# A change to a kernel

A Trainium2 kernel in raw Bass for eight cores. Each change is traced through the code before it is run; then its result is given, and at the end why.

## The inputs

From the reference program:

~~~python
D_MODEL = 1024
BATCH = 8
SEQ = 2048
DEPTH = 2
RET_HEADS = 4
RET_DK = D_MODEL // RET_HEADS
RET_DV = 2 * RET_DK
RET_CHUNK = 128
ROPE_BASE = 10000.0
HGRN_HEADS = 8
HGRN_DK = D_MODEL // HGRN_HEADS
HGRN_DV = D_MODEL // HGRN_HEADS
HGRN_CHUNK = 64
LB_FLOOR = 1e-30
FNET_GROUPS = 4
FNET_WIDTH = D_MODEL
FNET_GROUP_DIM = FNET_WIDTH // FNET_GROUPS
D_FF = 2816
CONV_W = 3
N_BRANCH = 3
EPS = 1e-6
RET_QK_W = RET_HEADS * RET_DK
RET_V_W = RET_HEADS * RET_DV
HGRN_K_W = HGRN_HEADS * HGRN_DK
HGRN_V_W = HGRN_HEADS * HGRN_DV
D_IN = 2 * RET_QK_W + 2 * RET_V_W + 3 * HGRN_K_W + 2 * HGRN_V_W + FNET_WIDTH + N_BRANCH * D_MODEL
def setup_inputs(seed: int = 0) -> dict:
    key = jax.random.key(seed)
    ks = jax.random.split(key, 14)
    f32 = jnp.float32
    def nrm(k, shape, fan_in):
        return jax.random.normal(k, shape, f32) * (fan_in ** -0.5)
    x = jax.random.normal(ks[0], (BATCH, SEQ, D_MODEL), f32)
    positions = jnp.tile(jnp.arange(SEQ, dtype=jnp.int32)[None, :], (BATCH, 1))
    norm_w = 1.0 + 0.05 * jax.random.normal(ks[1], (DEPTH, 4, D_MODEL), f32)
    w_in = nrm(ks[2], (DEPTH, D_MODEL, D_IN), D_MODEL)
    hgrn_lb_logits = jax.random.normal(ks[3], (2, DEPTH, HGRN_K_W), f32)
    hgrn_norm_w = 1.0 + 0.05 * jax.random.normal(ks[4], (DEPTH, HGRN_DV), f32)
    w_ret_o = nrm(ks[5], (DEPTH, RET_V_W, D_MODEL), RET_V_W)
    w_hgrn_o = nrm(ks[6], (DEPTH, HGRN_V_W, D_MODEL), HGRN_V_W)
    w_fnet = nrm(ks[7], (DEPTH, FNET_WIDTH, D_MODEL), FNET_WIDTH)
    w_out = nrm(ks[8], (DEPTH, D_MODEL, D_MODEL), D_MODEL)
    w_up = nrm(ks[9], (DEPTH, D_MODEL, 2 * D_FF), D_MODEL)
    conv_w = nrm(ks[10], (DEPTH, CONV_W, 2 * D_FF), CONV_W)
    conv_b = 0.01 * jax.random.normal(ks[11], (DEPTH, 2 * D_FF), f32)
    w_down = nrm(ks[12], (DEPTH, D_FF, D_MODEL), D_FF)
    return {"x": x, "positions": positions, "norm_w": norm_w, "w_in": w_in,
            "hgrn_lb_logits": hgrn_lb_logits, "hgrn_norm_w": hgrn_norm_w,
            "w_ret_o": w_ret_o, "w_hgrn_o": w_hgrn_o, "w_fnet": w_fnet, "w_out": w_out,
            "w_up": w_up, "conv_w": conv_w, "conv_b": conv_b, "w_down": w_down}
~~~

## The kernel

This version passes the check below. Parts that the changes do not touch are left out, as marked.

~~~python
import contextlib
import numpy as np
import concourse.bass as bass
import concourse.mybir as mybir
from concourse.bass_utils import run_bass_kernel_spmd
F32 = mybir.dt.float32
BF16 = mybir.dt.bfloat16
I32 = mybir.dt.int32
AF = mybir.ActivationFunctionType
ALU = mybir.AluOpType
D = 1024
S = 2048
DEPTH = 2
DFF = 2816
DIN = 15360
NT = 16
NG = 4
EPSV = 1e-6
C_RQ, C_RK, C_RV, C_RG, C_HQ, C_HZF, C_HZB, C_HI, C_HG, C_FU, C_GA = 0, 1024, 2048, 4096, 6144, 7168, 8192, 9216, 10240, 11264, 12288
# ... lines 20 to 26 left out
NPRM = 388
# ... lines 28 to 30 left out
class Steps:
    def __init__(self, sem, known, names):
        self.sem, self.known, self.names, self.n = sem, known, names, 0
    def step(self, *name):
        self.n += 1
        self.names[name] = self.n
        return self.sem, 1
    def here(self, *name):
        self.names[name] = self.n
    def after(self, *name):
        return self.sem, (self.known[name] if self.known else 1)
    def mine(self):
        return self.sem, self.n
class Ring:
    def __init__(self, tiles, sems):
        self.tiles, self.sems, self.k = tiles, sems, 0
    def load(self):
        self.k += 1
        return self.sems[(self.k - 1) % len(self.sems)], 16
    def tile(self, k):
        return self.tiles[k % len(self.tiles)]
    def landed(self, k):
        return self.sems[k % len(self.sems)], 16 * (k // len(self.sems) + 1)
def program(nc, known, names, nlayers):
    dx = nc.dram_tensor("x", [S, D], F32, kind="ExternalInput").ap()
    dpos = nc.dram_tensor("pos", [1, S], I32, kind="ExternalInput").ap()
    dnw = nc.dram_tensor("norm_w", [DEPTH * 4, D], F32, kind="ExternalInput").ap()
    dwin = nc.dram_tensor("w_in", [DEPTH, D, DIN], F32, kind="ExternalInput").ap()
    dwro = nc.dram_tensor("w_ret_o", [DEPTH, 2048, D], F32, kind="ExternalInput").ap()
    dwho = nc.dram_tensor("w_hgrn_o", [DEPTH, D, D], F32, kind="ExternalInput").ap()
    dwfn = nc.dram_tensor("w_fnet", [DEPTH, D, D], F32, kind="ExternalInput").ap()
    dwout = nc.dram_tensor("w_out", [DEPTH, D, D], F32, kind="ExternalInput").ap()
    dwup = nc.dram_tensor("w_up", [DEPTH, D, 2 * DFF], F32, kind="ExternalInput").ap()
    dwdn = nc.dram_tensor("w_down", [DEPTH, DFF, D], F32, kind="ExternalInput").ap()
# ... lines 65 to 71 stand in the diff
    es = contextlib.ExitStack()
    def sem(name):
        return es.enter_context(nc.semaphore(name))
    pe = Steps(sem("pe_done"), known and known["pe"], names["pe"])
    act = Steps(sem("act_done"), known and known["act"], names["act"])
    dve = Steps(sem("dve_done"), known and known["dve"], names["dve"])
    def tile(name, off, shape, dt):
        n = 1
        for d in shape:
            n *= d
        assert off % 4 == 0 and SB0 + off + n * (2 if dt == BF16 else 4) <= SB_END, (name, off, shape)
        t = nc.alloc_sbuf_tensor_at(name, [128, n], dt, offset=SB0 + off)[:]
        if len(shape) > 1:
            ax = " ".join("d%d" % i for i in range(len(shape)))
            t = t.rearrange("p (%s) -> p %s" % (ax, ax), **{"d%d" % i: shape[i] for i in range(len(shape) - 1)})
        return t
    class Map:
        def __init__(self, off):
            self.off = off
        def __call__(self, name, shape, dt):
            n = 2 if dt == BF16 else 4
            for d in shape:
                n *= d
# ... lines 95 to 101 stand in the diff
    def wcols(w, c0, n):
        return w.rearrange("(c p) n -> p c n", p=128)[:, :, c0:c0 + n]
    def rows(d):
        return d.rearrange("(t p) d -> p t d", p=128)
    def four(t):
        return t.rearrange("p (a b) -> p a b", a=4)
    m = Map(0)
    ident = m("ident", [128], BF16)
    onesb = m("onesb", [128], BF16)
    maskf = m("maskf", [128], I32)
    maskb = m("maskb", [128], I32)
    epsb = m("epsb", [1], F32)
    prm = m("prm", [NPRM], F32)
    hp = m("hp", [3, 2, 8], F32)
    cst32 = m("cst32", [512], F32)
    assert m.off <= 6144
    XNT_B = 6144
    MRG_B = XNT_B + 32768
    POOL_B = MRG_B + 65536
    xnT = tile("xnT", XNT_B, [8, S], BF16)
    merged = tile("merged", MRG_B, [8, S], F32)
    m = Map(POOL_B)
    n_nwb = m("n_nwb", [D], F32)
    n_xb = [m("n_xb%d" % i, [D], F32) for i in range(4)]
    n_junk = m("n_junk", [D], F32)
    n_xnb = [m("n_xnb%d" % i, [8, 128], BF16) for i in range(4)]
    n_sc = m("n_sc", [4, 4], F32)
    m = Map(POOL_B)
    r_pi = m("r_pi", [S], I32)
    r_pf = m("r_pf", [S], F32)
    r_u1 = m("r_u1", [S], F32)
    r_cos = m("r_cos", [S], F32)
    r_sin = m("r_sin", [S], F32)
    m = Map(POOL_B)
    r_qT = m("r_qT", [2, S], BF16)
    r_kT = m("r_kT", [2, S], BF16)
# ... lines 138 to 149 left out
    ra = m.off
# ... lines 151 to 154 left out
    r_wro = tile("r_wro", ra + 8192, [4, D], BF16)
    r_wga = Ring([tile("r_wga%d" % i, ra + 2048 * i, [8, 128], BF16) for i in range(4)], [sem("r_wga_in%d" % i) for i in range(4)])
    m = Map(POOL_B)
    h_e0 = m("h_e0", [2, 8], F32)
    h_e1 = m("h_e1", [2, 8], F32)
    h_hoT = m("h_hoT", [8, S], BF16)
    h_q = [m("h_q%d" % d, [S], BF16) for d in range(2)]
    h_k = [m("h_k%d" % d, [S], BF16) for d in range(2)]
    h_V = m("h_V", [NT, 128], BF16)
    h_Sbf = [m("h_Sbf%d" % d, [NT, 128], BF16) for d in range(2)]
    h_gate = m("h_gate", [S], BF16)
# ... lines 166 to 170 left out
    htmp = m.off
    h_q32 = m("h_q32", [512], F32)
    h_sgq = m("h_sgq", [512], F32)
    h_SG = [m("h_SG%d" % d, [512], F32) for d in range(2)]
    h_K = [m("h_K%d" % d, [512], F32) for d in range(2)]
    h_B = [m("h_B%d" % d, [512], F32) for d in range(2)]
    h_D = [m("h_D%d" % d, [512], F32) for d in range(2)]
    h_td = [m("h_td%d" % d, [4], F32) for d in range(2)]
    hend = m.off
    m = Map(htmp)
    h_kTt = [m("h_kTt%d" % d, [NT, 128], BF16) for d in range(2)]
    h_rstd = m("h_rstd", [512], F32)
    h_tq = m("h_tq", [512], F32)
    h_sqb = m("h_sqb", [512], BF16)
# ... lines 185 to 205 stand in the diff
    o_yb = [m("o_yb%d" % i, [D], F32) for i in range(4)]
    o_sc = m("o_sc", [4, 8], F32)
    o_mb = [m("o_mb%d" % i, [8, 128], BF16) for i in range(2)]
    o_w = m("o_w", [8, D], BF16)
    u_actT = tile("u_actT", MRG_B, [22, S], BF16)
    m = Map(MRG_B + 22 * S * 2)
    u_wdn = m("u_wdn", [22, D], BF16)
    uend = m.off
    u_raw = [m("u_raw%d" % i, [S + 2], F32) for i in range(2)]
    u_hc = [m("u_hc%d" % i, [S], F32) for i in range(2)]
    u_w = Ring([m("u_w%d" % i, [8, 128], BF16) for i in range(2)], [sem("u_w_in%d" % i) for i in range(2)])
    m = Map(uend)
    d_nwb = m("d_nwb", [D], F32)
    d_xb = [m("d_xb%d" % i, [D], F32) for i in range(3)]
    d_yb = [m("d_yb%d" % i, [D], F32) for i in range(3)]
    d_sc = m("d_sc", [3, 8], F32)
    cst_in, prm_in = Ring([cst32], [sem("cst_in")]), Ring([prm], [sem("prm_in")])
    nwb_in = Ring([None], [sem("nwb_in")])
# ... lines 224 to 230 stand in the diff
    d_st = Ring(d_yb, [sem("d_st%d" % i) for i in range(3)])
    def x_of(l):
        return rows(dx) if l == 0 else rows(dxs)
    def nk(l, ni):
        return 2 * l + (1 if ni else 0)
    def before_norm(l, ni):
        return ("o", l) if ni else ("u", l - 1)
    def norm_sp(e, l, ni):
        w = before_norm(l, ni)
        if w[1] >= 0:
            e.wait_ge(*dve.after("end", *w))
            ring = o_st if ni else d_st
            for i in range(min(len(ring.sems), ring.k)):
                e.wait_ge(*ring.landed(ring.k - 1 - i))
        e.dma_start(out=n_nwb, in_=dnw[l * 4 + ni:l * 4 + ni + 1, :].partition_broadcast(128)).then_inc(*nwb_in.load())
        src = rows(dxs) if ni else x_of(l)
        for t in range(NT):
            if t >= 4:
                e.wait_ge(*dve.after("xn", l, ni, t - 4))
            e.dma_start(out=n_xb[t % 4], in_=src[:, t, :]).then_inc(*nx_in.load())
    def norm_act(e, l, ni):
# ... lines 252 to 255 left out
        k0 = nk(l, ni) * NT
        def square(t):
            i = t % 4
            e.wait_ge(*act.mine())
            e.activation(out=n_junk, in_=n_xb[i], func=AF.Square, accum_out=n_sc[:, i, 0:1])._wait_ge(*nx_in.landed(k0 + t)).then_inc(*act.step("sq", l, ni, t))
            e.activation(out=n_sc[:, i, 1:2], in_=n_sc[:, i, 0:1], func=AF.Sqrt, scale=1.0 / D, bias=epsb)._wait_ge(*act.mine()).then_inc(*act.step("ms", l, ni, t))
        square(0)
        square(1)
        for t in range(NT):
            if t + 2 < NT:
                square(t + 2)
            e.activation(out=xnT[:, :, t * 128:(t + 1) * 128], in_=psb, func=AF.Copy)._wait_ge(*pe.after("tr", l, ni, t)).then_inc(*act.step("xnT", l, ni, t))
        act.here("end", "n", l, ni)
    def norm_dve(e, l, ni):
        e.wait_ge(*nwb_in.landed(4 * l + (2 if ni else 0)))
# ... lines 271 to 274 left out
        for t in range(NT):
# ... lines 276 to 279 left out
            e.scalar_tensor_tensor(out=n_xnb[i].rearrange("p a b -> p (a b)"), in0=n_xb[i], scalar=n_sc[:, i, 2:3], in1=n_nwb, op0=ALU.mult, op1=ALU.mult)._wait_ge(*dve.mine()).then_inc(*dve.step("xn", l, ni, t))
        dve.here("end", "n", l, ni)
    def norm_pe(e, l, ni):
# ... lines 283 to 286 left out
        for t in range(NT):
            if t >= 1:
                e.wait_ge(*act.after("xnT", l, ni, t - 1))
# ... lines 290 to 295 left out
    def ret_sp(e, l):
        e.wait_ge(*dve.after("end", "n", l, 0))
        e.dma_start(out=r_pi, in_=dpos[0:1, :].partition_broadcast(128)).then_inc(*pos_in.load())
    def ret_pool(e, l):
        e.wait_ge(*dve.after("end", "n", l, 0))
        for h in range(4):
            if h > 0:
                e.wait_ge(*pe.after("g", l, h - 1, 3, 3))
            e.dma_start(out=r_wq, in_=wcols(dwin[l], C_RQ + h * 256, 256)).then_inc(*wqk_in.load())
            e.dma_start(out=r_wk, in_=wcols(dwin[l], C_RK + h * 256, 256)).then_inc(wqk_in.sems[0], 16)
            if h > 0:
                e.wait_ge(*pe.after("y", l, h - 1, 3, 7))
            e.dma_start(out=r_wv, in_=wcols(dwin[l], C_RV + h * 512, 512)).then_inc(*wv_in.load())
            e.dma_start(out=r_mask, in_=dmask[h, :, :]).then_inc(*mask_in.load())
            e.wait_ge(*pe.after("qk", l, h, 1, 3))
            e.dma_start(out=r_wg, in_=wcols(dwin[l], C_RG + h * 512, 512)).then_inc(*wg_in.load())
# ... lines 312 to 318 left out
    def ret_pe(e, l):
        e.wait_ge(*act.after("end", "n", l, 0))
        for h in range(4):
# ... lines 322 to 350 left out
            for g in range(NG):
                gs = slice(g * 512, (g + 1) * 512)
# ... lines 353 to 427 left out
    def ret_dve(e, l):
# ... lines 429 to 432 left out
        e.tensor_tensor(out=r_pf, in0=r_u1, in1=r_pf, op=ALU.subtract)._wait_ge(*dve.mine()).then_inc(*dve.step("ang", l, 0))
        e.tensor_scalar(out=r_u1, in0=r_u1, scalar1=0.25, scalar2=None, op0=ALU.add)._wait_ge(*dve.mine()).then_inc(*dve.step("u2", l))
        e.wait_ge(*dve.mine())
        e.tensor_scalar(out=r_pf, in0=r_u1, scalar1=MAGIC, scalar2=MAGIC, op0=ALU.add, op1=ALU.subtract)._wait_ge(*act.after("sin", l)).then_inc(*dve.step("rnd2", l))
        e.tensor_tensor(out=r_pf, in0=r_u1, in1=r_pf, op=ALU.subtract)._wait_ge(*dve.mine()).then_inc(*dve.step("ang", l, 1))
        e.wait_ge(*act.after("cos", l))
        for h in range(4):
            if h > 0:
                e.wait_ge(*pe.after("sc", l, h - 1, 3, 15))
            for i in range(2):
                dst = (r_qT, r_kT)[i]
                for g in range(NG):
                    gs = slice(g * 512, (g + 1) * 512)
# ... lines 446 to 456 left out
            for g in range(NG):
                gs = slice(g * 512, (g + 1) * 512)
                for j in range(NT):
                    off = 1920 - 128 * j + 512 * g
# ... lines 461 to 472 left out
        for c in range(8):
            for g in range(NG):
                gs = slice(g * 512, (g + 1) * 512)
# ... lines 476 to 508 left out
    def hgrn_pe(e, l):
        e.wait_ge(*act.after("end", "r", l))
        e.wait_ge(*dve.after("end", "r", l))
        for h in range(8):
# ... lines 513 to 550 left out
            def scores(c):
                c0 = c * 128
                ab = bank4(6 + c % 2)
# ... lines 554 to 559 left out
            for c in range(NT):
                g = c // 4
                cs = slice(c * 128, (c + 1) * 128)
# ... lines 563 to 566 left out
                ob = bank4(g % 2)[:, c % 4, :]
# ... lines 568 to 586 left out
        for c in range(8):
# ... lines 588 to 590 left out
            for g in range(NG):
                gs = slice(g * 512, (g + 1) * 512)
# ... lines 593 to 601 left out
    def hgrn_act(e, l):
# ... lines 603 to 608 left out
        for h in range(8):
            for g in range(NG):
                gs = slice(g * 512, (g + 1) * 512)
# ... lines 612 to 654 left out
        for c in range(8):
            for g in range(NG):
# ... lines 657 to 659 left out
                e.activation(out=h_sgt, in_=ps[2 + g % 2], func=AF.Sigmoid)._wait_ge(*pe.after("hga", l, c, g)).then_inc(*act.step("hsga", l, c, g))
        act.here("end", "h", l)
    def hgrn_dve(e, l):
# ... lines 663 to 667 left out
        else:
            e.tensor_tensor(out=h_e0, in0=h_e0, in1=h_e1, op=ALU.add)._wait_ge(*act.after("e1", l)).then_inc(*dve.step("esum", l))
            e.reciprocal(out=h_e0, in_=h_e0)._wait_ge(*dve.mine()).then_inc(*dve.step("erec", l))
            e.tensor_tensor(out=hp[:, 0, :, :], in0=h_e1, in1=h_e0, op=ALU.mult)._wait_ge(*dve.mine()).then_inc(*dve.step("lb", l))
        e.tensor_scalar(out=hp[:, 1, :, :], in0=hp[:, 0, :, :], scalar1=-1.0, scalar2=1.0, op0=ALU.mult, op1=ALU.add)._wait_ge(*dve.mine()).then_inc(*dve.step("lb1", l))
        e.tensor_scalar(out=hp[:, 2, :, :], in0=hp[:, 1, :, :], scalar1=-1.0, scalar2=None, op0=ALU.mult)._wait_ge(*dve.mine()).then_inc(*dve.step("hp", l))
# ... lines 674 to 680 left out
        for h in range(8):
            if h > 0:
                e.wait_ge(*pe.after("o", l, h - 1, NT - 1))
            for g in range(NG):
                gs = slice(g * 512, (g + 1) * 512)
                bb = (g % 2) * 4
                e.wait_ge(*dve.mine())
                e.tensor_tensor(out=h_q32, in0=ps[bb], in1=h_sgq, op=ALU.mult)._wait_ge(*act.after("s3", l, h, g)).then_inc(*dve.step("hq32", l, h, g))
                e.tensor_tensor(out=h_gate[:, gs], in0=ps[bb + 3], in1=h_D[0], op=ALU.mult).then_inc(*dve.step("hgate", l, h, g))
                for d in range(2):
                    e.tensor_scalar(out=h_K[d], in0=h_SG[d], scalar1=hp[:, 2, d, h:h + 1], scalar2=hp[:, 1, d, h:h + 1], op0=ALU.mult, op1=ALU.add).then_inc(*dve.step("hK", l, h, g, d))
                for d in range(2):
                    e.tensor_tensor_scan(out=h_B[d], data0=h_rmk, data1=h_SG[d], initial=0.0, op0=ALU.mult, op1=ALU.add)._wait_ge(*act.after("lnf", l, h, g, d)).then_inc(*dve.step("hB", l, h, g, d))
                e.wait_ge(*dve.mine())
                for d in range(2):
                    if g > 0:
                        e.wait_ge(*act.after("E2", l, h, g - 1, d))
                    e.tensor_tensor(out=h_td[d], in0=four(h_B[d])[:, :, 127], in1=four(h_B[d])[:, :, 63], op=ALU.subtract).then_inc(*dve.step("htd", l, h, g, d))
                e.tensor_tensor(out=four(h_D[0]), in0=four(h_B[0]), in1=four(h_B[0])[:, :, 63:64].broadcast_to([128, 4, 128]), op=ALU.subtract).then_inc(*dve.step("hD", l, h, g, 0))
                e.tensor_tensor(out=h_D[1], in0=h_SG[1], in1=h_B[1], op=ALU.subtract).then_inc(*dve.step("hD1", l, h, g))
                e.wait_ge(*dve.mine())
                e.tensor_tensor(out=four(h_B[1]), in0=four(h_D[1]), in1=four(h_D[1])[:, :, 64:65].broadcast_to([128, 4, 128]), op=ALU.subtract)._wait_ge(*act.after("E1", l, h, g, 1)).then_inc(*dve.step("hD", l, h, g, 1))
                for d in range(2):
                    e.scalar_tensor_tensor(out=h_q[d][:, gs], in0=h_q32, scalar=HSCALE, in1=h_SG[d], op0=ALU.mult, op1=ALU.mult)._wait_ge(*act.after("ep", l, h, g, d)).then_inc(*dve.step("hq", l, h, g, d))
                for d in range(2):
                    e.tensor_tensor(out=h_k[d][:, gs], in0=h_K[d], in1=h_SG[d], op=ALU.mult)._wait_ge(*act.after("em", l, h, g, d)).then_inc(*dve.step("hk", l, h, g, d))
            for g in range(NG):
                e.tensor_copy(out=h_V[:, g * 4:(g + 1) * 4, :], in_=bank4(g))._wait_ge(*pe.after("hv", l, h, g)).then_inc(*dve.step("hV", l, h, g))
            if h > 0:
                e.wait_ge(*act.after("S", l, h - 1, NT - 1, 1))
# ... lines 711 to 713 left out
            for n in range(NT):
                for d in range(2):
                    c = n if d == 0 else NT - 1 - n
                    e.wait_ge(*dve.after("hS", l, h, n - 1, d) if n > 0 else dve.mine())
                    e.scalar_tensor_tensor(out=h_St[d], in0=h_St[d], scalar=h_Esc[d][:, 0, c:c + 1], in1=h_ut[d], op0=ALU.mult, op1=ALU.add)._wait_ge(*act.after("ut", l, h, n, d)).then_inc(*dve.step("hS", l, h, n, d))
            for c in range(NT):
# ... lines 720 to 723 left out
                    e.copy_predicated(out=h_AT[(c % 2) * 2 + d], mask=(maskf, maskb)[d], data=bank4(6 + c % 2)[:, d, :])._wait_ge(*pe.after("a", l, h, c)).then_inc(*dve.step("at", l, h, c, d))
                if c % 4 == 3:
                    g = c // 4
                    gs = slice(g * 512, (g + 1) * 512)
                    e.wait_ge(*dve.mine())
                    e.tensor_tensor(out=h_tq, in0=ps[g % 2], in1=h_rstd, op=ALU.mult)._wait_ge(*act.after("hrstd", l, h, g)).then_inc(*dve.step("htq", l, h, g))
                    e.scalar_tensor_tensor(out=h_hoT[:, h, gs], in0=h_tq, scalar=prm[:, P_HNW + l:P_HNW + l + 1], in1=h_gate[:, gs], op0=ALU.mult, op1=ALU.mult)._wait_ge(*dve.mine()).then_inc(*dve.step("ho", l, h, g))
        for c in range(8):
            for g in range(NG):
                gs = slice(g * 512, (g + 1) * 512)
                e.wait_ge(*dve.mine())
# ... lines 735 to 883 stand in the diff
        e.dma_start(out=o_nwb, in_=dnw[l * 4 + 1:l * 4 + 2, :].partition_broadcast(128)).then_inc(*nwb_in.load())
        for t in range(NT):
            i = t % 4
            if t >= 4:
                e.wait_ge(*dve.after("o_res", l, t - 4))
            e.dma_start(out=o_xb[i], in_=x_of(l)[:, t, :]).then_inc(*ox_in.load())
            if t >= 2:
                e.wait_ge(*dve.after("o_res", l, t - 2))
                e.dma_start(out=rows(dxs)[:, t - 2, :], in_=o_yb[(t - 2) % 4]).then_inc(*o_st.load())
        for t in (NT - 2, NT - 1):
            e.wait_ge(*dve.after("o_res", l, t))
            e.dma_start(out=rows(dxs)[:, t, :], in_=o_yb[t % 4]).then_inc(*o_st.load())
    def mix_pool(e, l):
        e.wait_ge(*dve.after("end", "f", l))
        e.dma_start(out=o_w, in_=dwout[l].rearrange("(c p) n -> p c n", p=128)).then_inc(*wout_in.load())
    def mix_pe(e, l):
        e.wait_ge(*dve.after("end", "f", l))
        e.wait_ge(*wout_in.landed(l))
# ... lines 902 to 909 left out
        pe.here("end", "o", l)
    def mix_act(e, l):
        e.wait_ge(*dve.after("end", "f", l))
        def narrow(t):
            if t >= 2:
                e.wait_ge(*pe.after("wo", l, t - 2))
            e.activation(out=o_mb[t % 2], in_=merged[:, :, t * 128:(t + 1) * 128], func=AF.Copy).then_inc(*act.step("mb", l, t))
        narrow(0)
        for t in range(NT):
# ... lines 919 to 921 left out
            if t >= 4:
                e.wait_ge(*o_st.landed(NT * l + t - 4))
# ... lines 924 to 926 left out
            e.activation(out=o_sc[:, i, 3:4], in_=o_sc[:, i, 2:3], func=AF.Sqrt, scale=1.0 / D, bias=epsb)._wait_ge(*dve.after("o_ss", l, t)).then_inc(*act.step("o_ms", l, t))
        act.here("end", "o", l)
    def mix_dve(e, l):
        e.wait_ge(*nwb_in.landed(4 * l + 1))
        for t in range(NT):
# ... lines 932 to 934 left out
            e.tensor_tensor(out=o_sc[:, i, 2:3], in0=o_sc[:, i, 0:1], in1=o_sc[:, i, 1:2], op=ALU.add)._wait_ge(*act.after("o_q1", l, t)).then_inc(*dve.step("o_ss", l, t))
            e.reciprocal(out=o_sc[:, i, 4:5], in_=o_sc[:, i, 3:4])._wait_ge(*act.after("o_ms", l, t)).then_inc(*dve.step("o_rs", l, t))
            e.wait_ge(*dve.mine())
            for hh in range(2):
                hs = slice(hh * 512, (hh + 1) * 512)
                e.scalar_tensor_tensor(out=o_yb[i][:, hs], in0=ps[(t % 2) * 2 + hh], scalar=o_sc[:, i, 4:5], in1=o_nwb[:, hs], op0=ALU.mult, op1=ALU.mult).then_inc(*dve.step("o_n%d" % hh, l, t))
            e.wait_ge(*dve.mine())
            e.tensor_tensor(out=o_yb[i], in0=o_yb[i], in1=o_xb[i], op=ALU.add)._wait_ge(*ox_in.landed(NT * l + t)).then_inc(*dve.step("o_res", l, t))
        dve.here("end", "o", l)
    def ffn_pool(e, l):
        e.wait_ge(*act.after("end", "n", l, 2))
        e.wait_ge(*dve.after("end", "n", l, 2))
        for f in range(22):
            for i in range(2):
                if f >= 1:
                    e.wait_ge(*pe.after("up", l, f - 1, i, 3))
                e.dma_start(out=u_w.tile(i), in_=wcols(dwup[l], i * DFF + f * 128, 128)).then_inc(*u_w.load())
            if f == 0:
                e.dma_start(out=u_wdn, in_=dwdn[l].rearrange("(f p) n -> p f n", p=128)).then_inc(*wdn_in.load())
    def ffn_pe(e, l):
        e.wait_ge(*act.after("end", "n", l, 2))
        for f in range(22):
            for i in range(2):
                e.wait_ge(*u_w.landed(44 * l + 2 * f + i))
# ... lines 959 to 975 left out
    def ffn_act(e, l):
        e.wait_ge(*dve.after("pad", l))
        for f in range(22):
            for i in range(2):
# ... lines 980 to 984 left out
                for g in range(NG):
                    gs = slice(g * 512, (g + 1) * 512)
# ... lines 987 to 1028 left out
    def ffn_sp(e, l):
# ... lines 1030 to 1039 left out
        for t in (NT - 2, NT - 1):
            e.wait_ge(*dve.after("d_res", l, t))
            e.dma_start(out=dst[:, t, :], in_=d_yb[t % 3]).then_inc(*d_st.load())
    block = es.enter_context(nc.Block())
    @block.sync
    def _(e):
        e.dma_start(out=cst32, in_=dcst[:, :]).then_inc(*cst_in.load())
        e.dma_start(out=prm, in_=dprm[:, :]).then_inc(*prm_in.load())
# ... lines 1048 to 1053 left out
        for i in range(3):
            e.wait_ge(*d_st.landed(d_st.k - 1 - i))
# ... lines 1056 to 1075 left out
    def _(e):
        e.wait_ge(*dve.after("consts"))
        e.wait_ge(*prm_in.landed(0))
# ... lines 1079 to 1087 left out
    def _(e):
        e.wait_ge(*cst_in.landed(0))
        for i, t in enumerate((ident, onesb, maskf, maskb)):
            e.tensor_copy(out=t, in_=cst32[:, i * 128:(i + 1) * 128]).then_inc(*dve.step("const"))
        e.memset(epsb, EPSV).then_inc(*dve.step("consts"))
        e.wait_ge(*prm_in.landed(0))
# ... lines 1094 to 1101 left out
    es.close()
# ... lines 1103 to 1109 left out
    return nc
def _constants():
    cst = np.zeros((128, 512), np.float32)
    cst[:, 0:128] = np.eye(128, dtype=np.float32)
    cst[:, 128:256] = 1.0
    s_ = np.arange(128)[:, None]; t_ = np.arange(128)[None, :]
    cst[:, 256:384] = (s_ <= t_).astype(np.float32)
    cst[:, 384:512] = (s_ >= t_).astype(np.float32)
    gam = 1.0 - 2.0 ** (-5.0 - np.arange(4, dtype=np.float64))
    m_ = np.arange(128)[:, None]; c_ = np.arange(3968)[None, :]
    rmask = np.stack([(256.0 ** -0.5) * g ** np.abs(c_ - 1920 - m_) for g in gam]).astype(np.float32)
# ... lines 1121 to 1131 stand in the diff
    if "nc" not in _CACHE:
# ... lines 1133 to 1139 stand in the diff
    prm[:, P_HNW:P_HNW + 2] = np.asarray(hgrn_norm_w, f32).T
    prm[:, P_CW:P_CW + 264] = np.asarray(conv_w, f32).reshape(DEPTH, 3, 44, 128).transpose(3, 0, 1, 2).reshape(128, 264)
    prm[:, P_CB:P_CB + 88] = np.asarray(conv_b, f32).reshape(DEPTH, 44, 128).transpose(2, 0, 1).reshape(128, 88)
    prm[:, P_IF] = (10000.0 ** (-np.arange(128, dtype=np.float32) / np.float32(128))).astype(f32)
# ... lines 1144 to 1150 stand in the diff
    res = run_bass_kernel_spmd(nc, in_maps, core_ids=list(range(8)))
    return np.stack([np.asarray(r["out"], f32) for r in res.results], axis=0)
~~~

## The check

Each version is built for the chip and then run in the instruction-level simulator with its race detector on. The run must end, and the outputs must be finite and agree with the reference within bounds. A version can fail by a data race, a semaphore race, a deadlock, NaN or inf, wrong values, a read of memory that it has not written, or a refusal by the build. The simulator fills memory that was never written with NaN and refuses most reads of bytes that still belong to an earlier tile.

## Change 1, to the kernel above

~~~diff
--- before.py
+++ after.py
@@ -65,7 +65,8 @@
     dprm = nc.dram_tensor("prm", [128, NPRM], F32, kind="ExternalInput").ap()
     dmask = nc.dram_tensor("rmask", [4, 128, 3968], F32, kind="ExternalInput").ap()
     dcg = nc.dram_tensor("cg", [2, 256, 256], F32, kind="ExternalInput").ap()
-    ddft = nc.dram_tensor("dft", [2, S, S], F32, kind="ExternalInput").ap()
+    ddft = nc.dram_tensor("dft", [4, 512, 512], F32, kind="ExternalInput").ap()
+    dfrow = nc.dram_tensor("frow", [128, 520], F32, kind="ExternalInput").ap()
     dcst = nc.dram_tensor("cst", [128, 512], F32, kind="ExternalInput").ap()
     dout = nc.dram_tensor("out", [S, D], F32, kind="ExternalOutput").ap()
     dxs = nc.dram_tensor("xs", [S, D], F32, kind="Internal").ap()
@@ -95,7 +96,8 @@
             t = tile(name, self.off, shape, dt)
             self.off += (n + 63) // 64 * 64
             return t
-    ps = [es.enter_context(nc.psum_tensor("ps%d" % b, [128, 512], F32))[:] for b in range(8)]
+    pt = es.enter_context(nc.psum_tensor("pt", [128, 4096], F32))[:]
+    ps = [pt[:, b * 512:(b + 1) * 512] for b in range(8)]
     def bank4(b):
         return ps[b].rearrange("p (a n) -> p a n", a=4)
     psb = ps[7].bitcast(BF16).rearrange("p (a b) -> p a b", a=8)
@@ -185,21 +187,26 @@
     h_sgt = tile("h_sgt", htmp, [512], F32)
     h_w = Ring([tile("h_w%d" % i, max(hend, m.off) + 2048 * i, [8, 128], BF16) for i in range(8)], [sem("h_w_in%d" % i) for i in range(8)])
     m = Map(POOL_B)
-    f_A = m("f_A", [NT, D], BF16)
-    f_B = m("f_B", [NT, D], BF16)
-    fend = m.off
-    f_Zc = m("f_Zc", [8, 256], BF16)
-    f_Zs = m("f_Zs", [8, 256], BF16)
-    f_fu = [m("f_fu%d" % i, [2, 256], BF16) for i in range(2)]
-    f_cg = m("f_cg", [2, 256], BF16)
-    f_sg = m("f_sg", [2, 256], BF16)
-    f_wfn = m("f_wfn", [8, D], BF16)
-    f_wfu = Ring([m("f_wfu%d" % i, [8, 256], BF16) for i in range(2)], [sem("f_wfu_in%d" % i) for i in range(2)])
-    m = Map(fend)
-    f_y = m("f_y", [8, 512], F32)
-    f_sgt = m("f_sgt", [512], F32)
-    f_tab = Ring([m("f_tab%d" % i, [512], BF16) for i in range(12)], [sem("f_tab_in%d" % i) for i in range(12)])
-    f_wga = Ring([m("f_wga%d" % i, [8, 128], BF16) for i in range(4)], [sem("f_wga_in%d" % i) for i in range(4)])
+    f_Z = [m("f_Z%d" % q, [4, D], BF16) for q in range(4)]
+    f_Zr = m("f_Zr", [D], BF16)
+    f_tab = [m("f_tab%d" % q, [4, 512], BF16) for q in range(4)]
+    f_row = m("f_row", [520], BF16)
+    f_cg = m("f_cg", [2, 2, 256], BF16)
+    fa = m.off
+    f_fold = [[m("f_fold%d_%d" % (i, q), [512], BF16) for q in range(4)] for i in range(4)]
+    f_mid = m("f_mid", [8], BF16)
+    fb = m.off
+    f_ehi = [m("f_ehi%d" % i, [2052], F32) for i in range(2)]
+    f_o = m("f_o", [1028], F32)
+    f_wfu = Ring([m("f_wfu%d" % i, [8, 128], BF16) for i in range(6)], [sem("f_wfu_in%d" % i) for i in range(6)])
+    m = Map(fb)
+    f_y = m("f_y", [8, S], BF16)
+    f_qt = m("f_qt", [1024], F32)
+    f_wfn = tile("f_wfn", fa, [8, D], BF16)
+    m = Map(POOL_B)
+    f_wga = Ring([m("f_wga%d" % i, [8, 128], BF16) for i in range(8)], [sem("f_wga_in%d" % i) for i in range(8)])
+    f_sg = [m("f_sg%d" % i, [512], F32) for i in range(2)]
+    f_tq = [m("f_tq%d" % i, [512], F32) for i in range(2)]
     m = Map(POOL_B)
     o_nwb = m("o_nwb", [D], F32)
     o_xb = [m("o_xb%d" % i, [D], F32) for i in range(4)]
@@ -224,7 +231,7 @@
     nx_in = Ring(n_xb, [sem("nx_in%d" % i) for i in range(4)])
     pos_in = Ring([r_pi], [sem("pos_in")])
     wqk_in, wv_in, mask_in, wg_in, wro_in = (Ring([None], [sem(n)]) for n in ("wqk_in", "wv_in", "mask_in", "wg_in", "wro_in"))
-    cg_in, wfn_in, wout_in, wdn_in = (Ring([None], [sem(n)]) for n in ("cg_in", "wfn_in", "wout_in", "wdn_in"))
+    cg_in, ftab_in, wfn_in, wout_in, wdn_in = (Ring([None], [sem(n)]) for n in ("cg_in", "ftab_in", "wfn_in", "wout_in", "wdn_in"))
     ox_in = Ring(o_xb, [sem("ox_in%d" % i) for i in range(4)])
     o_st = Ring(o_yb, [sem("o_st%d" % i) for i in range(4)])
     dx_in = Ring(d_xb, [sem("dx_in%d" % i) for i in range(3)])
@@ -735,149 +742,175 @@
                 e.tensor_tensor(out=h_tq, in0=ps[g % 2], in1=h_sgt, op=ALU.mult)._wait_ge(*act.after("hsga", l, c, g)).then_inc(*dve.step("htq2", l, c, g))
                 e.tensor_tensor(out=merged[:, c, gs], in0=merged[:, c, gs], in1=h_tq, op=ALU.add)._wait_ge(*dve.mine()).then_inc(*dve.step("hy", l, c, g))
         dve.here("end", "h", l)
-    units = [(tg, G) for tg in range(8) for G in range(4)]
     def fft_pool(e, l):
         e.wait_ge(*dve.after("end", "h", l))
-        e.dma_start(out=f_cg, in_=dcg[0].rearrange("(c p) n -> p c n", p=128)).then_inc(*cg_in.load())
-        e.dma_start(out=f_sg, in_=dcg[1].rearrange("(c p) n -> p c n", p=128)).then_inc(cg_in.sems[0], 16)
+        for ct in range(8):
+            if ct == 1:
+                e.dma_start(out=f_cg, in_=dcg.rearrange("z (c p) n -> p z c n", p=128)).then_inc(*cg_in.load())
+            if ct >= 6:
+                e.wait_ge(*pe.after("fu", l, ct - 6))
+            e.dma_start(out=f_wfu.tile(8 * l + ct), in_=wcols(dwin[l], C_FU + ct * 128, 128)).then_inc(*f_wfu.load())
+        for q in range(4):
+            e.dma_start(out=f_tab[q], in_=ddft[q].rearrange("(t p) m -> p t m", p=128)).then_inc(ftab_in.sems[0], 16)
+        e.dma_start(out=f_row, in_=dfrow[:, :]).then_inc(*ftab_in.load())
+        e.wait_ge(*pe.after("fz", l, 3, 3))
         e.dma_start(out=f_wfn, in_=dwfn[l].rearrange("(c p) n -> p c n", p=128)).then_inc(*wfn_in.load())
-        for i, (tg, G) in enumerate(units):
-            if i >= 2:
-                e.wait_ge(*pe.after("fu", l, i - 2))
-            e.dma_start(out=f_wfu.tile(i), in_=wcols(dwin[l], C_FU + G * 256, 256)).then_inc(*f_wfu.load())
-        e.wait_ge(*pe.after("ab", l, 7, 1, 1, 1))
-        n, kw = 0, 0
-        for kg in range(NG):
-            for i in range(NT):
-                for s in range(2):
-                    if n >= 12:
-                        e.wait_ge(*pe.after("dft", l, n - 12))
-                    e.dma_start(out=f_tab.tile(128 * l + n), in_=ddft[s, i * 128:(i + 1) * 128, kg * 512:(kg + 1) * 512]).then_inc(*f_tab.load())
-                    n += 1
-            for c in range(8):
-                if kw >= 4:
-                    e.wait_ge(*pe.after("fga", l, (kw - 4) // 8, (kw - 4) % 8))
-                e.dma_start(out=f_wga.tile(32 * l + kw), in_=wcols(dwin[l], C_GA + 2048 + c * 128, 128)).then_inc(*f_wga.load())
-                kw += 1
+        e.wait_ge(*pe.after("fp", l, 7))
+        for c in range(8):
+            e.dma_start(out=f_wga.tile(8 * l + c), in_=wcols(dwin[l], C_GA + 2048 + c * 128, 128)).then_inc(*f_wga.load())
     def fft_pe(e, l):
         e.wait_ge(*dve.after("end", "h", l))
-        def fu(i):
-            tg, G = units[i]
-            e.wait_ge(*f_wfu.landed(32 * l + i))
-            if i >= 2:
-                e.wait_ge(*act.after("fu", l, i - 2))
+        def fu(ct):
+            e.wait_ge(*f_wfu.landed(8 * l + ct))
+            for b in (2, 3, 0, 1):
+                if ct > 0 and b == 2:
+                    e.wait_ge(*act.after("fhi", l, ct - 1))
+                elif ct > 0 and b == 0:
+                    e.wait_ge(*dve.after("fo", l, ct - 1))
+                for k in range(8):
+                    r = e.matmul(ps[b], lhsT=f_wfu.tile(8 * l + ct)[:, k, :], rhs=xnT[:, k, b * 512:(b + 1) * 512], start=k == 0, stop=k == 7)
+                if b == 3:
+                    r.then_inc(*pe.step("fuh", l, ct))
+                elif b == 1:
+                    r.then_inc(*pe.step("fu", l, ct))
+        def fz(G):
+            if G == 0:
+                e.wait_ge(cg_in.sems[0], 16 * (l + 1))
+            for q in range(4):
+                if q >= 2 or G > 0:
+                    e.wait_ge(*(act.after("fz", l, G, q - 2) if q >= 2 else act.after("fz", l, G - 1, q + 2)))
+                e.wait_ge(*dve.after("fold", l, 2 * G + 1, q))
+                for j in range(4):
+                    ob = pt[:, (4 + 2 * (q % 2)) * 512 + j * 256:(4 + 2 * (q % 2)) * 512 + (j + 1) * 256]
+                    for cc in range(2):
+                        r = e.matmul(ob, lhsT=f_fold[(2 * G + cc) % 4][q][:, j * 128:(j + 1) * 128], rhs=f_cg[:, q // 2, cc, :], start=cc == 0, stop=cc == 1)
+                r.then_inc(*pe.step("fz", l, G, q))
+        for ct in range(8):
+            fu(ct)
+            if ct in (2, 4, 6):
+                fz(ct // 2 - 1)
+        e.wait_ge(*dve.after("fmid", l, 7))
+        e.wait_ge(*dve.after("fo", l, 7))
+        for G in range(4):
             for cc in range(2):
+                r = e.matmul(pt[0:1, G * 256:(G + 1) * 256], lhsT=f_mid[:, 2 * G + cc:2 * G + cc + 1], rhs=f_cg[:, 0, cc, :], start=cc == 0, stop=cc == 1)
+        r.then_inc(*pe.step("fzr", l))
+        fz(3)
+        e.wait_ge(ftab_in.sems[0], 80 * (l + 1))
+        e.wait_ge(*act.after("fzr", l))
+        for c in range(8):
+            cs = slice(c * 128, (c + 1) * 128)
+            b0 = 4 * (c % 2)
+            if c >= 2:
+                e.wait_ge(*dve.after("fy", l, c - 2))
+            else:
+                e.wait_ge(*act.after("fz", l, 3, 3))
+            for q, b in ((3, 2), (2, 3), (0, 0), (1, 1)):
+                for j in range(4):
+                    r = e.matmul(ps[b0 + b], lhsT=f_Z[q][:, j, cs], rhs=f_tab[q][:, j, :], start=j == 0, stop=j == 3 and q in (1, 2))
+                if q == 3:
+                    for j in range(4):
+                        e.matmul(ps[b0 + b][:, 0:1], lhsT=f_Z[0][:, j, cs], rhs=f_row[:, 512 + j:513 + j], start=False, stop=False)
+                    r = e.matmul(ps[b0 + b][:, 0:1], lhsT=f_Zr[0:1, cs], rhs=f_row[0:1, 516:517], start=False, stop=True)
+                elif q == 0:
+                    r = e.matmul(ps[b0 + b], lhsT=f_Zr[0:1, cs], rhs=f_row[0:1, 0:512], start=False, stop=True)
+                if q == 2:
+                    r.then_inc(*pe.step("fq", l, c))
+            r.then_inc(*pe.step("fp", l, c))
+        e.wait_ge(*wfn_in.landed(l))
+        e.wait_ge(*dve.after("fy", l, 7))
+        for c in range(8):
+            e.wait_ge(*f_wga.landed(8 * l + c))
+            for g in range(NG):
+                gs = slice(g * 512, (g + 1) * 512)
+                b0 = 2 * (g % 4)
+                n = c * NG + g
+                if n >= 4:
+                    e.wait_ge(*dve.after("ft", l, c - 1, g))
                 for k in range(8):
-                    r = e.matmul(ps[(i % 2) * 2 + cc][:, 0:256], lhsT=f_wfu.tile(i)[:, k, cc * 128:(cc + 1) * 128], rhs=xnT[:, k, tg * 256:(tg + 1) * 256], start=k == 0, stop=k == 7)
-            r.then_inc(*pe.step("fu", l, i))
-        fu(0)
-        e.wait_ge(cg_in.sems[0], 32 * (l + 1))
-        for i, (tg, G) in enumerate(units):
-            if i + 1 < len(units):
-                fu(i + 1)
-            e.wait_ge(*act.after("fu", l, i))
-            if G == 0 and tg > 0:
-                e.wait_ge(*act.after("ab", l, tg - 1, 1, 1, 0))
-                e.wait_ge(*dve.after("ab", l, tg - 1, 1, 1, 1))
-            elif G > 0:
-                e.wait_ge(*dve.after("zz", l, i - 1, 1, 1))
-            for z in range(2):
-                for c2 in range(2):
-                    for cc in range(2):
-                        r = e.matmul(ps[4 + 2 * z + c2][:, 0:256], lhsT=(f_cg, f_sg)[z][:, cc, c2 * 128:(c2 + 1) * 128], rhs=f_fu[i % 2][:, cc, :], start=cc == 0, stop=cc == 1)
-                    r.then_inc(*pe.step("zz", l, i, z, c2))
-            if G == 3:
-                e.wait_ge(*dve.after("zz", l, i, 1, 1))
-                if tg == 0:
-                    e.wait_ge(*wfn_in.landed(l))
-                n = 0
-                for t2 in range(2):
-                    for z in range(2):
-                        for half in range(2):
-                            if n >= 4:
-                                e.wait_ge(*(act if half == 0 else dve).after("ab", l, tg, t2 - 1, z, half))
-                            for c in range(8):
-                                r = e.matmul(ps[4 + n % 4], lhsT=(f_Zc, f_Zs)[z][:, c, t2 * 128:(t2 + 1) * 128], rhs=f_wfn[:, c, half * 512:(half + 1) * 512], start=c == 0, stop=c == 7)
-                            r.then_inc(*pe.step("ab", l, tg, t2, z, half))
-                            n += 1
-        e.wait_ge(*act.after("ab", l, 7, 1, 1, 0))
-        e.wait_ge(*dve.after("ab", l, 7, 1, 1, 1))
-        n, kw = 0, 0
-        for kg in range(NG):
-            ks = slice(kg * 512, (kg + 1) * 512)
-            for i in range(NT):
-                for s in range(2):
-                    e.wait_ge(*f_tab.landed(128 * l + n + s))
-                for c in range(8):
-                    if i == 0 and kg > 0:
-                        if c < 2:
-                            e.wait_ge(*act.after("fsg", l, kg - 1, 6 + c))
-                        else:
-                            e.wait_ge(*act.after("fy", l, kg - 1, c))
-                    e.matmul(ps[c], lhsT=f_A[:, i, c * 128:(c + 1) * 128], rhs=f_tab.tile(128 * l + n), start=i == 0, stop=False)
-                    r = e.matmul(ps[c], lhsT=f_B[:, i, c * 128:(c + 1) * 128], rhs=f_tab.tile(128 * l + n + 1), start=False, stop=i == NT - 1)
-                r.then_inc(*pe.step("dft", l, n))
-                pe.here("dft", l, n + 1)
-                n += 2
-            for c in range(8):
-                e.wait_ge(*f_wga.landed(32 * l + kw))
-                if c < 2:
-                    e.wait_ge(*act.after("fy", l, kg, 1))
-                else:
-                    e.wait_ge(*act.after("fsg", l, kg, c - 2))
+                    r = e.matmul(ps[b0], lhsT=f_wga.tile(8 * l + c)[:, k, :], rhs=xnT[:, k, gs], start=k == 0, stop=k == 7)
+                r.then_inc(*pe.step("fga", l, c, g))
                 for k in range(8):
-                    r = e.matmul(ps[c % 2], lhsT=f_wga.tile(32 * l + kw)[:, k, :], rhs=xnT[:, k, ks], start=k == 0, stop=k == 7)
-                r.then_inc(*pe.step("fga", l, kg, c))
-                kw += 1
+                    r = e.matmul(ps[b0 + 1], lhsT=f_wfn[:, k, c * 128:(c + 1) * 128], rhs=f_y[:, k, gs], start=k == 0, stop=k == 7)
+                r.then_inc(*pe.step("fw", l, c, g))
         pe.here("end", "f", l)
     def fft_act(e, l):
         e.wait_ge(*pe.after("end", "h", l))
-        e.wait_ge(*dve.after("end", "h", l))
-        def fu(i):
-            if i >= 2:
-                e.wait_ge(*pe.after("zz", l, i - 2, 1, 1))
-            for cc in range(2):
-                r = e.activation(out=f_fu[i % 2][:, cc, :], in_=ps[(i % 2) * 2 + cc][:, 0:256], func=AF.Copy)._wait_ge(*pe.after("fu", l, i)).then_inc(*act.step("fu", l, i))
-        fu(0)
-        for i, (tg, G) in enumerate(units):
-            if i + 1 < len(units):
-                fu(i + 1)
-            if G == 3:
-                n = 0
-                for t2 in range(2):
-                    for z in range(2):
-                        e.activation(out=(f_A, f_B)[z][:, tg * 2 + t2, 0:512], in_=ps[4 + n % 4], func=AF.Copy)._wait_ge(*pe.after("ab", l, tg, t2, z, 0)).then_inc(*act.step("ab", l, tg, t2, z, 0))
-                        n += 2
-        for kg in range(NG):
-            if kg > 0:
-                e.wait_ge(*dve.after("fm", l, kg - 1, 7))
-            for c in range(8):
-                e.activation(out=f_y[:, c, :], in_=ps[c], func=AF.Copy)._wait_ge(*pe.after("dft", l, (kg * NT + NT - 1) * 2)).then_inc(*act.step("fy", l, kg, c))
-            for c in range(8):
-                if c > 0:
-                    e.wait_ge(*dve.after("fmul", l, kg, c - 1))
-                e.activation(out=f_sgt, in_=ps[c % 2], func=AF.Sigmoid)._wait_ge(*pe.after("fga", l, kg, c)).then_inc(*act.step("fsg", l, kg, c))
+        e.wait_ge(*dve.after("fpad", l))
+        def fz(G):
+            for q in range(4):
+                zb = (4 + 2 * (q % 2)) * 512
+                e.activation(out=f_Z[q][:, :, G * 256:(G + 1) * 256], in_=pt[:, zb:zb + 1024].rearrange("p (a b) -> p a b", a=4), func=AF.Copy)._wait_ge(*pe.after("fz", l, G, q)).then_inc(*act.step("fz", l, G, q))
+        for ct in range(8):
+            if ct >= 2:
+                e.wait_ge(*dve.after("fold", l, ct - 2, 3))
+                e.wait_ge(*dve.after("fmid", l, ct - 2))
+            e.activation(out=f_ehi[ct % 2][:, 1024:2048], in_=pt[:, 1024:2048], func=AF.Copy)._wait_ge(*pe.after("fuh", l, ct)).then_inc(*act.step("fhi", l, ct))
+            if ct in (2, 4, 6):
+                fz(ct // 2 - 1)
+        e.activation(out=f_Zr[0:1, :], in_=pt[0:1, 0:1024], func=AF.Copy)._wait_ge(*pe.after("fzr", l)).then_inc(*act.step("fzr", l))
+        fz(3)
+        for c in range(8):
+            b0 = 4 * (c % 2)
+            if c == 0:
+                e.wait_ge(*dve.after("fold", l, 7, 3))
+                e.wait_ge(*dve.after("fmid", l, 7))
+                e.wait_ge(*pe.after("fu", l, 7))
+            else:
+                e.wait_ge(*dve.after("fy", l, c - 1))
+            e.activation(out=f_qt, in_=pt[:, (b0 + 2) * 512:(b0 + 4) * 512], func=AF.Copy)._wait_ge(*pe.after("fq", l, c)).then_inc(*act.step("fq", l, c))
+            e.activation(out=f_y[:, c, 1024:1025], in_=ps[b0 + 2][:, 0:1], func=AF.Copy).then_inc(*act.step("fy1", l, c))
+            e.activation(out=f_y[:, c, 0:1], in_=ps[b0][:, 0:1], func=AF.Copy)._wait_ge(*pe.after("fp", l, c)).then_inc(*act.step("fy0", l, c))
+        for c in range(8):
+            for g in range(NG):
+                n = c * NG + g
+                if n >= 2:
+                    e.wait_ge(*dve.after("ft", l, (n - 2) // 4, (n - 2) % 4))
+                elif n == 0:
+                    e.wait_ge(*pe.after("fp", l, 7))
+                e.activation(out=f_sg[n % 2], in_=ps[2 * (g % 4)], func=AF.Sigmoid)._wait_ge(*pe.after("fga", l, c, g)).then_inc(*act.step("fsg", l, c, g))
         act.here("end", "f", l)
     def fft_dve(e, l):
         e.wait_ge(*pe.after("end", "h", l))
+        e.wait_ge(*act.after("end", "h", l))
         e.wait_ge(*dve.after("end", "h", l))
-        for i, (tg, G) in enumerate(units):
-            if G == 0 and tg > 0:
-                e.wait_ge(*pe.after("ab", l, tg - 1, 1, 1, 1))
-            for z in range(2):
-                for c2 in range(2):
-                    e.tensor_copy(out=(f_Zc, f_Zs)[z][:, G * 2 + c2, :], in_=ps[4 + 2 * z + c2][:, 0:256])._wait_ge(*pe.after("zz", l, i, z, c2)).then_inc(*dve.step("zz", l, i, z, c2))
-            if G == 3:
-                n = 1
-                for t2 in range(2):
-                    for z in range(2):
-                        e.tensor_copy(out=(f_A, f_B)[z][:, tg * 2 + t2, 512:1024], in_=ps[4 + n % 4])._wait_ge(*pe.after("ab", l, tg, t2, z, 1)).then_inc(*dve.step("ab", l, tg, t2, z, 1))
-                        n += 2
-        for kg in range(NG):
-            ks = slice(kg * 512, (kg + 1) * 512)
-            for c in range(8):
-                e.tensor_tensor(out=f_y[:, c, :], in0=f_y[:, c, :], in1=f_sgt, op=ALU.mult)._wait_ge(*act.after("fsg", l, kg, c)).then_inc(*dve.step("fmul", l, kg, c))
-                e.tensor_tensor(out=merged[:, c, ks], in0=merged[:, c, ks], in1=f_y[:, c, :], op=ALU.add)._wait_ge(*dve.mine()).then_inc(*dve.step("fm", l, kg, c))
+        for i in range(2):
+            e.memset(f_ehi[i][:, 2048:2049], 0.0).then_inc(*dve.step("fpad", l))
+        e.memset(f_o[:, 1024:1025], 0.0).then_inc(*dve.step("fpad", l))
+        e.wait_ge(*dve.mine())
+        for ct in range(8):
+            x = f_ehi[ct % 2]
+            fold = f_fold[ct % 4]
+            e.wait_ge(*act.after("fhi", l, ct))
+            if ct > 0:
+                e.wait_ge(*dve.mine())
+            e.tensor_tensor(out=x[:, 0:1024], in0=pt[:, 0:1024], in1=x[:, 2048:1024:-1], op=ALU.add)._wait_ge(*pe.after("fu", l, ct)).then_inc(*dve.step("fe", l, ct))
+            e.tensor_tensor(out=f_o[:, 0:1024], in0=pt[:, 0:1024], in1=x[:, 2048:1024:-1], op=ALU.subtract).then_inc(*dve.step("fo", l, ct))
+            if ct >= 4:
+                e.wait_ge(*pe.after("fz", l, ct // 2 - 2, 3))
+            e.wait_ge(*dve.mine())
+            e.tensor_tensor(out=fold[0], in0=x[:, 0:512], in1=x[:, 1024:512:-1], op=ALU.add).then_inc(*dve.step("fold", l, ct, 0))
+            e.tensor_tensor(out=fold[1], in0=x[:, 0:512], in1=x[:, 1024:512:-1], op=ALU.subtract).then_inc(*dve.step("fold", l, ct, 1))
+            e.tensor_tensor(out=fold[2], in0=f_o[:, 1:513], in1=f_o[:, 1023:511:-1], op=ALU.add).then_inc(*dve.step("fold", l, ct, 2))
+            e.tensor_tensor(out=fold[3], in0=f_o[:, 0:512], in1=f_o[:, 1024:512:-1], op=ALU.subtract).then_inc(*dve.step("fold", l, ct, 3))
+            e.tensor_copy(out=f_mid[:, ct:ct + 1], in_=x[:, 512:513]).then_inc(*dve.step("fmid", l, ct))
+        for c in range(8):
+            b0 = 4 * (c % 2)
+            y = f_y[:, c, :]
+            e.wait_ge(*act.after("fy0", l, c))
+            e.tensor_tensor(out=y[:, 2:1024:2], in0=ps[b0][:, 1:512], in1=f_qt[:, 1:512], op=ALU.subtract).then_inc(*dve.step("fy_", l, c, 0))
+            e.tensor_tensor(out=y[:, 2046:1024:-2], in0=ps[b0][:, 1:512], in1=f_qt[:, 1:512], op=ALU.add).then_inc(*dve.step("fy_", l, c, 1))
+            e.tensor_tensor(out=y[:, 1:1024:2], in0=ps[b0 + 1], in1=f_qt[:, 512:1024], op=ALU.subtract).then_inc(*dve.step("fy_", l, c, 2))
+            e.tensor_tensor(out=y[:, 2047:1024:-2], in0=ps[b0 + 1], in1=f_qt[:, 512:1024], op=ALU.add).then_inc(*dve.step("fy", l, c))
+        for c in range(8):
+            for g in range(NG):
+                gs = slice(g * 512, (g + 1) * 512)
+                n = c * NG + g
+                if n >= 2:
+                    e.wait_ge(*dve.after("fm", l, (n - 2) // 4, (n - 2) % 4))
+                e.wait_ge(*act.after("fsg", l, c, g))
+                e.tensor_tensor(out=f_tq[n % 2], in0=ps[2 * (g % 4) + 1], in1=f_sg[n % 2], op=ALU.mult)._wait_ge(*pe.after("fw", l, c, g)).then_inc(*dve.step("ft", l, c, g))
+                e.tensor_tensor(out=merged[:, c, gs], in0=merged[:, c, gs], in1=f_tq[n % 2], op=ALU.add)._wait_ge(*dve.mine()).then_inc(*dve.step("fm", l, c, g))
         dve.here("end", "f", l)
     def mix_sp(e, l):
         e.wait_ge(*dve.after("end", "f", l))
@@ -1121,11 +1154,19 @@
     i_ = np.arange(256, dtype=np.float64)
     ang = 2 * np.pi * np.outer(i_, i_) / 256.0
     cg = np.stack([np.cos(ang), np.sin(ang)]).astype(np.float32) / 16.0
-    n_ = np.arange(S, dtype=np.int64)
-    nk = (np.outer(n_, n_) % S).astype(np.float64)
-    ang = 2 * np.pi * nk / S
-    dft = np.stack([np.cos(ang), -np.sin(ang)]).astype(np.float32) / np.float32(np.sqrt(S))
-    return cst, rmask, cg, dft
+    n_ = np.arange(512, dtype=np.float64)[:, None]
+    m_ = np.arange(512, dtype=np.float64)[None, :]
+    w = np.pi / 1024.0
+    dft = np.stack([np.cos(w * n_ * 2 * m_), np.cos(w * n_ * (2 * m_ + 1)), np.sin(w * (n_ + 1) * (2 * m_ + 1)), np.sin(w * n_ * 2 * m_)])
+    dft[2, 511, :] *= 0.5
+    dft[3, 0, :] = 0.0
+    frow = np.zeros((128, 520))
+    frow[0, 0:512] = np.cos(np.pi * m_[0])
+    frow[:, 512:516] = np.cos(np.pi * n_).reshape(4, 128).T
+    frow[0, 516] = 1.0
+    dft = (dft / np.sqrt(S)).astype(np.float32)
+    frow = (frow / np.sqrt(S)).astype(np.float32)
+    return cst, rmask, cg, dft, frow
 _CACHE = {}
 def kernel(x, positions, norm_w, w_in, hgrn_lb_logits, hgrn_norm_w, w_ret_o, w_hgrn_o, w_fnet, w_out,
            w_up, conv_w, conv_b, w_down):
@@ -1133,7 +1174,7 @@
         _CACHE["nc"] = build_program()
         _CACHE["const"] = _constants()
     nc = _CACHE["nc"]
-    cst, rmask, cg, dft = _CACHE["const"]
+    cst, rmask, cg, dft, frow = _CACHE["const"]
     f32 = np.float32
     prm = np.zeros((128, NPRM), f32)
     prm[:, P_LBL:P_LBL + 32] = np.asarray(hgrn_lb_logits, f32).reshape(2, DEPTH, 8, 128).transpose(3, 0, 1, 2).reshape(128, 32)
@@ -1144,7 +1185,7 @@
     shared = dict(norm_w=np.ascontiguousarray(np.asarray(norm_w, f32).reshape(DEPTH * 4, D)),
                   w_in=np.asarray(w_in, f32), w_ret_o=np.asarray(w_ret_o, f32), w_hgrn_o=np.asarray(w_hgrn_o, f32),
                   w_fnet=np.asarray(w_fnet, f32), w_out=np.asarray(w_out, f32), w_up=np.asarray(w_up, f32),
-                  w_down=np.asarray(w_down, f32), prm=prm, rmask=rmask, cg=cg, dft=dft, cst=cst)
+                  w_down=np.asarray(w_down, f32), prm=prm, rmask=rmask, cg=cg, dft=dft, frow=frow, cst=cst)
     xs = np.asarray(x, f32)
     pos = np.asarray(positions, np.int32)
     in_maps = [dict(shared, x=np.ascontiguousarray(xs[b]), pos=np.ascontiguousarray(pos[b:b + 1])) for b in range(8)]
~~~

### Trace

1. Hunks, in order.
- `ddft` becomes [4,512,512]; a new input `dfrow` is [128,520].
- The eight PSUM tensors become one `pt` of 4096 fp32 per partition, with `ps[b]` as 512-column slices; `psb` and `bank4` derive from those.
- The SBUF maps of the Fourier branch are replaced: `f_Z`, `f_Zr`, `f_tab`, `f_row`, `f_cg`, `f_fold`, `f_mid`, `f_ehi`, `f_o`, `f_wfu`; overlays `f_y`, `f_qt`, `f_wfn`, `f_wga`, `f_sg`, `f_tq`.
- A semaphore `ftab_in` is added.
- `fft_pool`, `fft_pe`, `fft_act` and `fft_dve` are rewritten.
- The host tables and the input dictionary change.

2. Space. `f_Z` 4×8192 = 32768, `f_Zr` 2048, `f_tab` 16384, `f_row` 1088, `f_cg` 2048: `fa` = 54336. `f_fold` 16384 gives 70720 and `f_mid` 64 gives `fb` = 70784. First overlay: `f_ehi` 2×8256, `f_o` 4160, `f_wfu` 12288 = 32960. Second: `f_y` 32768 plus `f_qt` 4096 = 36864. The end is 107648 past POOL_B = 104448, so 212096. The passing FFN map ends at 38912+90112+45056+16512+16384+4096 = 211072, 1024 bytes lower. `SB0` and `SB_END` are left out. The hgrn map prints 102656 bytes plus the left-out names (`h_AT`, `h_St`, `h_Esc`, `h_ut`, `h_rmk` among them), so it ends near the same place. No overflow can be shown.

3. PSUM slices. A 4096 fp32 row is 16 KiB, all eight banks, and each slice is one 2 KiB bank. Every matmul output stays in one bank: `fz` outputs are 256 columns at multiples of 256. Engine reads spanning two banks (`pt[:, 0:1024]`) are allowed; the Trainium skill's errata page says one instruction may read several PSUM banks. Each DVE operation has one PSUM tensor input at most.

4. Pool counts. `f_wfu` has 6 tiles and 8 loads a layer, so load number is 8l+ct, as `landed(8 * l + ct)` expects. Loads ct=6,7 reuse the tiles of ct=0,1 behind `fu`. `cg_in` gets 16 a layer and PE waits 16(l+1). `ftab_in` gets 4+1 loads, 80(l+1). Five DMAs share that semaphore, but the wait is for the full sum. `f_wga` is 8 tiles and 8 loads.

5. Which accesses do the overlays endanger? `f_wfn` at `fa` covers exactly the 16384 bytes of `f_fold`; the load waits `fz` (3,3), the last reader, which itself follows every fold write. `f_wga`, `f_sg`, `f_tq` take 24576 bytes over `f_Z`; the loads and the first sigmoid wait `fp` 7, the last matmul on `f_Z`, and `f_tq` follows the sigmoid. `f_y`/`f_qt` cover `f_ehi`, `f_o` and `f_wfu`; ACT at c=0 waits fold (7,3), `fmid` 7 and PE `fu` 7. DVE writes `f_y` only after `fy0`.

6. Fold loop, ct=0. PE writes banks 2,3 and then 0,1. ACT copies 2,3 into `x[1024:2048]` after `fuh`. DVE reads `x[2048:1024:-1]`, elements 2048 down to 1025; 2048 is the zero pad, and `dve.mine()` follows the memsets. `fe` writes 0:1024, disjoint from what it reads. Then `fold[0]` reads 1024..513, all written, after another `dve.mine()`. `f_o[:, 1024:512:-1]` reaches the pad at 1024. Nothing past 2048 or 1024 is read.

7. ct=4: ACT waits fold (2,3) and `fmid` 2 before rewriting `f_ehi[0]`; DVE waits `fz` (0,3) before rewriting `f_fold[0]`. ct=7: `fz` (1,3) frees `f_fold[3]`. The `dve.mine()` at ct>0 orders the `f_o` rewrite. On PE, bank 2 waits `fhi` ct-1 and bank 0 waits `fo` ct-1, so readers are gone.

8. Could PE, ACT and DVE lock? PE order: fu 0,1,2, fz 0, fu 3,4, fz 1, fu 5,6, fz 2, fu 7, `fzr`, fz 3. ACT: fhi 0,1,2, fz 0, fhi 3,4, fz 1, and so on, ending `fzr`, fz 3. fz 0 needs folds 0,1, which need only fu 1 and fhi 1. DVE ct=4 needs fz 0, already ahead of fu 3. fz 2 needs fold 5, ahead of it on every queue. `fzr` needs `fmid` 7, whose own wait is fz 1. Each chain points backwards.

9. fz banks: q=0 uses 4,5; q=1 uses 6,7; q=2 waits ACT (G,0); the next group waits (G-1, q+2). Four groups share two banks, but each finishes before the next `start`, so the bit-clearing costs nothing: the Trainium skill's PSUM page says `first_mm` clears bits, not data.

10. Spectrum loop. c=0 uses banks 0–3 after `fzr` and fz (3,3) are copied; c=1 uses 4–7; c=2 waits `fy` 0, which follows ACT's `fq`, `fy1`, `fy0`. `fq` is on the last q=2 matmul, after the whole q=3 group, so both copied banks are complete. The q=3 bank gets five single-column matmuls with `start=False`; bits are set, so column 0 accumulates. The matmuls that write columns 1–511 carry no `stop`. That flag has no effect on hardware by the same page; whether the simulator objects is unknown.

11. Arithmetic. Cosine even k uses e[n]+e[1024-n] with the n=512 term through `f_Zr` and cos(πm); odd k uses the difference, and its 512 term is zero. Sine odd k uses o[n+1]+o[1023-n]; at n=511 this doubles o[512], and the table halves it. Sine even k uses the difference, with row 0 zeroed, which removes o[0]. k=1024 is summed in column 0 of the sine-even bank, where sin is 0. Signs: `y[k]` subtracts, `y[2048-k]` adds. Slices: 2..1022 is 511, 2046..1026 is 511, 1..1023 is 512, 2047..1025 is 512; 0 and 1024 come from ACT. All 2048 are written. `frow[:, 512:516]` reshaped (4,128).T matches n = 128j+p. Applying `w_fnet` after the sequence transform commutes with the old order.

12. Gate loop. Banks 2g and 2g+1; n>=4 waits `ft` of (c-1,g), which read 2g+1 after the sigmoid had read 2g. `f_sg[n%2]` waits `ft` n-2; `f_tq[n%2]` waits `fm` n-2. PE first waits `fy` 7, which frees all banks. The last trip, n=31, releases `end f`; mix loads wait for it.

13. The removed ACT wait on DVE's `end h` is replaced by `fpad`, which DVE issues after that point. Negative steps are plain access patterns, and every SBUF operand starts at partition 0.

14. No failing line is found. The riskiest new access is `f_y` and `f_qt` laid over `f_ehi`, `f_o` and `f_wfu`, closed by the three waits at c=0. What remains open is unseen: the exact SBUF limit, `bitcast` on a PSUM slice, and the missing `stop`. A pass is forecast.

Verdict before the run: it passes the check (chance of passing: 77 in 100).

### Result

The version passed the check. It also gave the right result on a Trainium2 chip.

## Why change 1 passed

A near version failed with a data race:

~~~text
RaceCondition: Single-core race (core 0)
WRITE(f_wfn_180) without proper synchronization with prior op READ(f_fold2_0_160) which is PE instruction #8521, but this WRITE is only synchronized with PE instructions through #8520. The current op is SDMA packets on SWDGE queue 0 (qPoolDynamic) engines 0,1,2,3,4,5,6,7,8,9,10,11,12,13,14,15 (#102 on engine 0).
Prior Instruction I-11285 :  PE Matmult out=[dt.float32@pt_set+2048:[[4096, 128], [1, 256]]] in=[dt.bfloat16@f_cg_151_set:[[1024, 128], [1, 256]], dt.bfloat16@f_fold2_0_160_set:[[512, 128], [1, 128]]] start_tensor_calc=True stop_tensor_calc=False tile_size=(128, 128) tile_position=(0, 0) 
[cut]
~~~

From that version to this one:

~~~diff
--- before.py
+++ after.py
@@ -754,5 +754,5 @@
             e.dma_start(out=f_tab[q], in_=ddft[q].rearrange("(t p) m -> p t m", p=128)).then_inc(ftab_in.sems[0], 16)
         e.dma_start(out=f_row, in_=dfrow[:, :]).then_inc(*ftab_in.load())
-        e.wait_ge(*pe.after("fzr", l))
+        e.wait_ge(*pe.after("fz", l, 3, 3))
         e.dma_start(out=f_wfn, in_=dwfn[l].rearrange("(c p) n -> p c n", p=128)).then_inc(*wfn_in.load())
         e.wait_ge(*pe.after("fp", l, 7))
~~~

`f_wfn = tile("f_wfn", fa, [8, D], BF16)` lies exactly on the 16 `f_fold` tiles (16 × 1024 = 16384 bytes). The Pool DMA that fills it must therefore follow the last matmul that reads a fold. That is the last one of `fz(3)`, and `e.wait_ge(*pe.after("fz", l, 3, 3))` names it. Matmuls start and complete in order (skill page on TensorE), so this one count covers the earlier reads. Every fold write precedes it too, through the PE wait on `dve.after("fold", l, 2 * G + 1, q)`.

The near version waited on `fzr` instead. PE issues `fzr` just before `fz(3)`, and it reads only `f_mid` and `f_cg`, neither of them under `f_wfn`. The message shows the gap: the write is ordered only through PE #8520, while #8521 reads `f_fold2_0`. Its output at `pt` element 2048 is bank 4, and start is true with stop false. That fits the first matmul of `fz(3)`, with G=3, cc=0, q=0, and (2·3+0)%4 = 2.

Another overlay, `f_y` and `f_qt` on `f_ehi`, `f_o` and `f_wfu`, is held by the three ACT waits at c=0; removing those was not run.

The trace in hindsight. The forecast was right. Step 5 decided it: it matched the 16384 bytes of `f_wfn` to `f_fold` and named `fz` (3,3) as the last reader, the wait that the near version lacked. Step 14 ranked the `f_y` overlay as riskiest; the run shows only that the `f_wfn` overlay breaks with an earlier wait. Step 2 rested on the left-out `SB0`, `SB_END` and hgrn tiles. The pass settles that 212096 bytes fit, that the `bitcast` of a PSUM slice is accepted, and that the simulator accepts the q=3 bank with `stop` only on its last single-column matmul. The right result on the chip supports these too.

To carry over. When a DMA target is laid over operands of an earlier stage, list every reader of those bytes and check that the wait covers the last in issue order on each engine, and is not merely on an earlier step that reads other buffers.
